# A change to a kernel

A Trainium2 kernel in Tile. Each change is traced through the code before it is run; then its result is given, and at the end why.

## The inputs

From the reference program:

~~~python
D_MODEL = 2048
BATCH = 1
SEQ = 256
DEPTH = 2
CTX_LEN = 256
GRID_W = 64
D_MIX = D_MODEL
HEAD_DIM = 128
ATTN_W = D_MIX // 2
N_HEADS = ATTN_W // HEAD_DIM
N_KV_HEADS = 2
GQA_GROUP = N_HEADS // N_KV_HEADS
KV_W = N_KV_HEADS * HEAD_DIM
POOL_W = D_MIX // 4
POOL_WINDOWS = (2, 4, 8, 16)
POOL_GROUPS = len(POOL_WINDOWS)
POOL_GC = POOL_W // POOL_GROUPS
FOURIER_W = D_MIX - ATTN_W - POOL_W
FOURIER_GROUPS = 4
FOURIER_GC = FOURIER_W // FOURIER_GROUPS
OFF_Q = 0
OFF_K = OFF_Q + ATTN_W
OFF_V = OFF_K + KV_W
OFF_POOL = OFF_V + KV_W
OFF_FOURIER = OFF_POOL + POOL_W
OFF_GATE = OFF_FOURIER + FOURIER_W
IN_W = OFF_GATE + D_MIX
Q_BLOCK = 128
ROPE_THETA = 10000.0
AXIS_ROT = HEAD_DIM // 2
EPS = 1e-6
DEPTH_2 = 1
D_MIX_2 = D_MODEL
GM_WIDTH = D_MIX_2 // 2
LRU_WIDTH = D_MIX_2 - GM_WIDTH
CHUNK = 128
GM_HEADS = 8
GM_HEAD_DIM = GM_WIDTH // GM_HEADS
LRU_HEADS = 8
LRU_BLOCK = LRU_WIDTH // LRU_HEADS
LRU_CONV = 4
LRU_C = 8.0
FFN_MULT = 3
D_FF = FFN_MULT * D_MODEL
def setup_inputs(seed=0):
    out = dict(first_inputs(seed))
    for name, value in second_inputs(seed + 1).items():
        if name != "x":
            out[name + "_2"] = value
    return out
def setup_inputs(seed=0):
    import zlib
    import numpy as np
    out = dict(_drawn_inputs(seed))
    spreads = {}
    factors = {'ctx': 3.182,
     'ada_b': 5.725,
     'norm_g': 8.0,
     'q_norm_g': 8.0,
     'k_norm_g': 8.0,
     'pool_scale': 8.0,
     'gm_v_g_2': 3.728,
     'gm_v_b_2': 21.489,
     'lru_ba_2': 24.499,
     'lru_bx_2': 8.0,
     'ffn_conv_b_2': 4.719}
    for name, (base, spread) in spreads.items():
        noise = np.random.default_rng([zlib.crc32(name.encode()), seed]).standard_normal(out[name].shape)
        drawn = base * np.exp(spread * noise) if base else spread * noise
        out[name] = __import__('jax').numpy.asarray(drawn.astype(out[name].dtype))
    for name, factor in factors.items():
        out[name] = (out[name] * factor).astype(out[name].dtype)
    return out
~~~

## The kernel

This version passes the check below. Parts that the changes do not touch are left out, as marked.

~~~python
from collections import deque
from contextlib import ExitStack, nullcontext
from functools import partial
import concourse.bass as bass
import concourse.tile as tile
from concourse import mybir
F32 = mybir.dt.float32
F32R = mybir.dt.float32r
AF = mybir.ActivationFunctionType
ALU = mybir.AluOpType
AX = mybir.AxisListType
PSUM = bass.MemoryType.PSUM
DRAM = bass.MemoryType.DRAM
P = 128
D = 2048
KT = D // P
NX = 256
NT = 512
IN_W = 4608
DFF = 6144
EPS = 1e-6
LN_EPS = 1e-5
WINDOWS = (2, 4, 8, 16)
def f(ap):
    return ap.bitcast(F32)
class Kern:
    def __init__(self, ctx, tc, a, out):
        self.tc, self.nc, self.a, self.out = tc, tc.nc, a, out
        self.pg = ctx.enter_context(tc.tile_pool(name="pg", bufs=1))
        self.ps = ctx.enter_context(tc.tile_pool(name="ps", bufs=1, space=PSUM))
        self.dr = ctx.enter_context(tc.tile_pool(name="dr", bufs=1, space=DRAM))
        self.q_slot = 0
        self.halves = {}
        self.queue, self.active = deque(), []
        self.slot, self.start_rate, self.start_acc, self.spent = 0, 0.5, 0.0, 0.0
        self.nacc = 0
        self.late = self.hot = False
    def A(self, name, dt=F32, shape=(P, 512)):
        return self.pg.tile(list(shape), dt, tag="A", bufs=48, name=name)
    def B(self, name, dt=F32, shape=(P, 512)):
        return self.pg.tile(list(shape), dt, tag="B", bufs=12, name=name)
    def C(self, name, dt=F32, shape=(P, 512)):
        return self.pg.tile(list(shape), dt, tag="C", bufs=8, name=name)
    def S(self, name, dt=F32, shape=(P, 512)):
        return self.pg.tile(list(shape), dt, tag="S", bufs=7, name=name)
    def half(self, name, i):
        if i % 2 == 0:
            self.halves[name] = self.C(name)
        return self.halves[name][:, (i % 2) * 256:(i % 2 + 1) * 256]
    def E(self, name, shape=(P, 512)):
        return self.pg.tile(list(shape), F32, tag="E", bufs=2, name=name)
    def one(self, name, shape, dt=F32, bufs=1):
        return self.pg.tile(list(shape), dt, tag=name, bufs=bufs, name=name)
    def small(self, name, shape):
        return self.pg.tile(list(shape), F32, tag="sm%d" % shape[-1], bufs=6 if shape[-1] < 64 else 2, name=name)
    BANKS = {"acc": 4, "misc": 3, "ada": 1}
    def bank(self, tag, name):
        return self.ps.tile([P, 512], F32, tag=tag, bufs=self.BANKS[tag], name=name)
    def accs(self, n, ring=None):
        if ring is None:
            ring = ["acc"] * 4 + (["ada"] if self.late else [])
        r = [self.bank(ring[(self.nacc + i) % len(ring)], "acc") for i in range(n)]
        self.nacc += n
        return r
    def misc(self, name="misc"):
        return self.bank("misc", name)
    def _issue(self, kind, src, nk, width):
        if kind == "page":
            raw = self.B("apage")
        else:
            raw = self.pg.tile([P, 1024], F32, tag="wraw", bufs=5, name="wraw")
        dst = raw[:, :width]
        if nk > 1:
            dst = dst.rearrange("p (k c) -> p k c", k=nk)
            src = src.rearrange("(k p) c -> p k c", p=P)
        self.nc.sync.dma_start(dst, src)
        return raw
    def _split(self, raw, width):
        hi = self.pg.tile([P, 1024], F32R, tag="whi", bufs=3, name="whi")
        lo = self.pg.tile([P, 1024], F32R, tag="wlo", bufs=3, name="wlo")
        with self.tc.high_priority() if self.hot else nullcontext():
            self.split(hi[:, :width], lo[:, :width], raw[:, :width])
        return hi, lo
    def execute(self, steps, ahead=3):
        plan = [r for st in steps for r in st[0]]
        ready = []
        p = nsplit = live = 0
        for reqs, fn in steps:
            n = len(reqs)
            if not n:
                fn()
                continue
            while len(ready) < min(len(plan), p + n + max(ahead, 2 * n)):
                ready.append(self._issue(*plan[len(ready)]))
            while nsplit < len(ready) and (plan[nsplit][0] != "w" or live < 3):
                if plan[nsplit][0] == "w":
                    ready[nsplit] = self._split(ready[nsplit], plan[nsplit][3])
# ... lines 98 to 104 left out
        self.flush()
    def defer(self, fn, *args):
        self.queue.append((fn, args))
    def rate(self, r):
        self.start_rate, self.start_acc = r, 0.0
    def _advance(self, item):
        try:
            item[0] = self.slot + next(item[1])
        except StopIteration:
            self.active.remove(item)
    def tick(self):
        self.slot += 1
        for item in list(self.active):
            if item[0] <= self.slot:
                self._advance(item)
        self.start_acc = min(self.start_acc + self.start_rate, 4.0)
        while self.start_acc >= 1.0 and self.queue and len(self.active) < 4:
            self.start_acc -= 1.0
            fn, args = self.queue.popleft()
            g = fn(*args)
            if g is not None:
# ... lines 126 to 128 left out
    def flush(self):
        self.until(lambda: not (self.queue or self.active))
    def until(self, cond):
        for _ in range(10000):
            if cond():
                return
            self.tick()
        raise RuntimeError("tasks that never end")
    def spend(self, us):
        self.spent += us
        while self.spent >= 1.25:
            self.spent -= 1.25
            self.tick()
    @staticmethod
    def mix_in(main, bg, first=0, per=1.0):
        out, bg, acc = [], list(bg), 0.0
        for i, st in enumerate(main):
            out.append(st)
            if i >= first:
                acc += per
                while acc >= 1.0 and bg:
                    out.append(bg.pop(0))
                    acc -= 1.0
        return out, bg
    def chunks(self, ncols, ks):
        kc = 1024 // ncols
        return [ks[i:i + kc] for i in range(0, len(ks), kc)]
    def req(self, w, c0, ncols, ch):
        return "w", w[ch[0] * P:(ch[-1] + 1) * P, c0:c0 + ncols], len(ch), len(ch) * ncols
    def mm3(self, out, lhi, llo, rhi, rlo, start, stop):
        mm = self.nc.tensor.matmul
        mm(out, lhi, rhi, start=start, stop=False)
        mm(out, lhi, rlo, start=False, stop=False)
        mm(out, llo, rhi, start=False, stop=stop)
    def proj_steps(self, w, c0, ncols, ks, body, merge):
        chs = self.chunks(ncols, ks)
        groups = [[ch] for ch in chs[:-merge]] + [chs[-merge:]]
        def step(i, chs, *ws):
            terms = [(k, kk * ncols, hi, lo) for ch, (hi, lo) in zip(chs, ws) for kk, k in enumerate(ch)]
            body(terms, i == 0, i == len(groups) - 1)
        return [([self.req(w, c0, ncols, ch) for ch in g], partial(step, i, g)) for i, g in enumerate(groups)]
    def proj_fm(self, w, c0, ncols, ks, hi, lo, n, evac, tags=None, merge=None):
        per = 512 // n
        nt = ncols // P
        banks = []
        def body(terms, first, last):
            if first:
                banks.extend(self.accs(nt // per, tags))
            for t in range(nt):
                b, i = divmod(t, per)
                dst = banks[b][:, i * n:(i + 1) * n]
                for x, (k, o, whi, wlo) in enumerate(terms):
                    cs = slice(o + t * P, o + (t + 1) * P)
                    self.mm3(dst, whi[:, cs], wlo[:, cs], hi(k), lo(k), first and x == 0 and i == 0,
                             last and x == len(terms) - 1 and i == per - 1)
                if last and i == per - 1:
                    evac(b, banks[b])
                self.spend(len(terms) * 3 * n / 2400.0)
        return self.proj_steps(w, c0, ncols, ks, body, merge or (2 if ncols == 1024 and tags is None else 1))
    def proj_tm(self, w, c0, ncols, ks, hi, lo, ntok, evac, tags=None, merge=None):
        nh = ncols // 512
        banks = []
        def body(terms, first, last):
            if first:
                banks.extend(self.accs(nh * ntok, tags))
            for h in range(nh):
                for t in range(ntok):
                    ps = banks[h * ntok + t]
                    for x, (k, o, whi, wlo) in enumerate(terms):
                        cs = slice(o + h * 512, o + (h + 1) * 512)
                        self.mm3(ps, hi(k)[:, t * P:(t + 1) * P], lo(k)[:, t * P:(t + 1) * P], whi[:, cs], wlo[:, cs],
                                 first and x == 0, last and x == len(terms) - 1)
                    if last:
                        evac(t, h, ps)
                    self.spend(len(terms) * 3 * 512 / 2400.0)
        return self.proj_steps(w, c0, ncols, ks, body, merge or (2 if ncols == 1024 and tags is None else 1))
    def split(self, hi, lo, src):
        self.nc.scalar.copy(hi, src)
        self.nc.vector.tensor_tensor(lo, src, f(hi), ALU.subtract)
    def ada_round(self, l, f0, n):
        w = self.a["ada_w"]
        kp = 512 // n
        kc = max(2, kp)
        st = {}
        def step(k0, *ws):
            nc = self.nc
            if k0 == 0:
                st["ps"] = self.bank("ada", "ada_ps")
            for kk in range(0, kc, 2):
                for j in range(4):
                    k = kk + j // 2
                    o = k % kp * n
                    nc.tensor.matmul(st["ps"][32 * j:32 * j + 32, :n], self.cstat[:, k0 + k, :],
                                     ws[k // kp * 2 + j % 2][:, o:o + n],
                                     start=k0 + kk == 0, stop=k0 + kk == KT - 2, tile_position=(0, 32 * j))
            if k0 + kc == KT:
                self.ada_sb = self.S("ada_sb")
                nc.scalar.copy(self.ada_sb[:, :n], st["ps"][:, :n])
        return [([("page", w[l, k * P:(k + kp) * P, c0:c0 + n], kp, 512)
                  for k in range(k0, k0 + kc, kp) for c0 in (f0, D + f0)], partial(step, k0)) for k0 in range(0, KT, kc)]
    def ada_finish(self, l, f0, n):
        nc = self.nc
        nb = n // P
        sb = self.ada_sb
        tp = self.misc("ada_t")
        for b in range(nb):
            nc.tensor.transpose(tp[:, b * P:(b + 1) * P], sb[:, b * P:(b + 1) * P], self.ident)
        tv = tp[:, :n].rearrange("p (b j m) -> p b j m", b=nb, m=32)
        ad = self.ad[l]
        t0 = f0 // P
        for i in range(2):
            s = slice(i * KT + t0, i * KT + t0 + nb)
            nc.vector.tensor_tensor(ad[:, s, :], tv[:, :, i, 0:2],
                                    self.adab[l][:, s].unsqueeze(2).to_broadcast([P, nb, 2]), ALU.add)
# ... lines 243 to 246 left out
    def ada_span(self, l, c0, nm):
        w = self.a["ada_w"]
        acc = []
        def step(k0, wt):
            nc = self.nc
            if k0 == 0:
                acc.append(self.E("acc0"))
                if nm == 2:
                    acc.append(self.bank("ada", "acc1"))
            for k in (k0, k0 + 1):
                x = wt[:, (k - k0) * 512:(k - k0 + 1) * 512]
                for m in range(nm):
                    cm = self.silu_c[:, m * 16 + k:m * 16 + k + 1]
                    if k == 0:
                        nc.vector.tensor_scalar(acc[m], x, cm, None, ALU.mult)
                    else:
                        nc.vector.scalar_tensor_tensor(acc[m], x, cm, acc[m], ALU.mult, ALU.add)
            if k0 == KT - 2:
                sums = []
                for m in range(nm):
                    sums.append(self.S("ada_acc"))
                    nc.scalar.copy(sums[m], acc[m])
                self.defer(self.ada_sum, l, c0, sums)
        return [([("raw", w[l, k * P:(k + 2) * P, c0:c0 + 512], 2, 1024)],
                 partial(step, k)) for k in range(0, KT, 2)]
    def ada_sum(self, l, c0, sums):
# ... lines 273 to 276 left out
        ps = self.misc("ada_ps")
# ... lines 278 to 288 left out
        t0 = c0 // P
        bias = self.adab[l][:, t0:t0 + 4].rearrange("p (j b) -> p b j", j=2)
        for m in range(nm):
            o = ad[:, t0:t0 + 4, m].rearrange("p (j b) -> p b j", j=2)
            nc.vector.tensor_tensor(o, tv[:, :, 2 * m:2 * m + 2, 0], bias, ALU.add)
        if 16 <= t0 < 32:
            ng = self.col("norm_g", l * 16 + t0 - 16, 4).unsqueeze(2).to_broadcast([P, 4, 2])
            nc.vector.scalar_tensor_tensor(self.gs[l][:, t0 - 16:t0 - 12, :], ad[:, t0:t0 + 4, :], 1.0, ng,
                                           ALU.add, ALU.mult)
    def col(self, name, i0=0, n=1):
        o = self.cmap[name] + i0
        return self.cols[:, o:o + n]
    def setup(self):
# ... lines 302 to 319 left out
        self.silu_c = th
        self.cstat = self.E("cstat", shape=(P, KT, 32))
        nc.vector.memset(self.cstat, 0.0)
        for m in range(2):
# ... lines 324 to 329 left out
    def columns(self, q, group):
        for _ in self.columns_later(q, group):
            pass
# ... lines 333 to 347 left out
    def dft_consts(self):
        nc, a = self.nc, self.a
        q = nc.gpsimd
        self.cn = self.C("cn", shape=(P, 2, 256))
        self.sn = self.C("sn", shape=(P, 2, 256))
        self.rcnt = self.one("rcnt", [P, 4, 16])
        self.ccsc = self.C("ccsc", shape=(P, 256))
        q.dma_start(self.ccsc, a["k_ccsc"])
        q.dma_start(self.rcnt, a["k_rcnt"].partition_broadcast(P))
        q.dma_start(self.cn, a["k_cn"].rearrange("(t p) m -> p t m", p=P))
        q.dma_start(self.sn, a["k_sn"].rearrange("(t p) m -> p t m", p=P))
    def setup_late(self):
# ... lines 360 to 370 left out
        for g in groups:
            self.defer(self.columns_later, q, g)
    def rope_consts(self, l):
        nc, a = self.nc, self.a
        q = nc.gpsimd
# ... lines 376 to 381 left out
        for n, sc in (("q", scale), ("k", 1.0)):
# ... lines 383 to 394 left out
            self.tab[n], self.gb[n] = t, g
    def mix_consts(self, l):
        nc, a = self.nc, self.a
        q = nc.gpsimd
# ... lines 399 to 415 left out
    def rstd_small(self, out, ss, n):
        nc = self.nc
        nc.vector.tensor_scalar(out, ss, 1.0 / n, EPS, ALU.mult, ALU.add)
        nc.gpsimd.tensor_tensor(out, out, self.nhalf[:, :out.shape[-1]], ALU.pow)
    def token_sums(self, sq, nt):
        s = self.misc("ssum")
        for t in range(nt):
            self.nc.tensor.matmul(s[:, t:t + 1], sq[:, t * P:(t + 1) * P], self.ones[:, 0:1], start=True, stop=True)
        return s[:, :nt]
    def rstd_col(self, sq, nt, n):
        s = self.token_sums(sq, nt)
        col = self.small("rs_col", (P, 4))[:, :nt]
        self.rstd_small(col, s, n)
        return col
    def rstd_tokens(self, sq, nt, n):
        return self.bcast_cols(self.rstd_col(sq, nt, n), nt)
    def bcast_cols(self, col, nt):
        nc = self.nc
        r = self.misc("rbc")
        for t in range(nt):
            b = self.small("bcw", (P, P))
            if t % 2:
                nc.scalar.activation(b, self.ident, AF.Copy, scale=col[:, t:t + 1])
            else:
                nc.vector.tensor_scalar(b, self.ident, col[:, t:t + 1], None, ALU.mult)
            nc.tensor.matmul(r[:, t * P:(t + 1) * P], self.ones, b, start=True, stop=True)
        return r
    def load_x(self):
        nc, a = self.nc, self.a
        xs = (a["x"][0], a["ctx"][0])
        ssp = self.one("ssp", [P, 4, 4])
        rs = self.one("rs0", [P, 4])
        xt = [[], [], [], []]
        for j in range(4):
            for t in range(4):
                x = self.A("xt")
                nc.sync.dma_start(x, xs[t // 2][(t % 2) * P:(t % 2 + 1) * P, j * 512:(j + 1) * 512])
                junk = self.S("junk")
                nc.scalar.activation(junk, x, AF.Square, accum_out=ssp[:, t, j:j + 1])
                xt[j].append(x)
        for k in range(KT):
            tp = self.misc("xT")
            for t in range(4):
                nc.tensor.transpose(tp[:, t * P:(t + 1) * P], xt[k // 4][t][:, k % 4 * P:(k % 4 + 1) * P], self.ident)
            self.xT.append(self.A("xT"))
            nc.vector.tensor_copy(self.xT[k], tp)
        ss = self.one("ss0", [P, 4])
        nc.vector.tensor_reduce(ss, ssp, axis=AX.X, op=ALU.add)
        self.rstd_small(rs, ss, D)
        rb = self.bcast_cols(rs, 4)
        self.rb0 = self.E("rb0")
        nc.scalar.copy(self.rb0, rb)
    def h_layer0(self, k):
        hi, lo = self.A("hhi", F32R), self.A("hlo", F32R)
        for m in range(2):
            s = slice(m * 256, (m + 1) * 256)
            self.modulate(0, k, m, self.rb0[:, s], hi[:, s], lo[:, s])
        self.h.append((hi, lo))
    def modulate(self, l, k, m, rb, hi, lo):
        nc = self.nc
        y = self.S("xn")
        sh = self.ad[l][:, k, m:m + 1]
        nc.vector.scalar_tensor_tensor(y[:, :256], self.xT[k][:, m * 256:(m + 1) * 256], self.gs[l][:, k, m:m + 1], rb,
                                       ALU.mult, ALU.mult)
        nc.scalar.activation(hi, y[:, :256], AF.Identity, bias=sh)
        nc.vector.scalar_tensor_tensor(lo, y[:, :256], sh, f(hi), ALU.add, ALU.subtract)
    def end_startup(self):
        self.hot = True
        self.in_order.__exit__(None, None, None)
    def spill_x(self, ks):
        if 0 in ks:
            self.xd = self.dr.tile([D, NT], F32, name="xd")
        dep = mybir.DependencyInfo(mybir.DependencyClass.Sync, mybir.DependencyReason.DATA)
        for k in ks:
            ins = self.nc.sync.dma_start(self.xd[k * P:(k + 1) * P, :], self.xT[k])
            self.tc.add_manual_dep(getattr(ins, "ins", ins), self.fin, dep, reason="after the startup's loads")
    def Q(self, name):
        return self.A(name) if self.l == 0 else self.B(name)
    def qk_post(self, n, t, y, nh):
        nc = self.nc
        w = nh * P
        z = self.S("qz")
        yv = y[:, :w].rearrange("p (h d) -> p h d", h=nh)
        zv = z[:, :w].rearrange("p (h d) -> p h d", h=nh)
        nc.scalar.activation(z[:, :w], y[:, :w], AF.Square)
        ss = self.small("qss", (P, 4))[:, :nh]
        nc.vector.tensor_reduce(ss, zv, axis=AX.X, op=ALU.add)
        rs = self.small("qrs", (P, 4))[:, :nh]
        self.rstd_small(rs, ss, P)
        nc.vector.tensor_tensor(yv, yv, rs.unsqueeze(2).to_broadcast([P, nh, P]), ALU.mult)
        if t >= 2:
            nc.gpsimd.tensor_tensor(yv, yv, self.gb[n].unsqueeze(1).to_broadcast([P, nh, P]), ALU.mult)
            return
        tab = self.tab[n]
        z5 = z[:, :w].rearrange("p (h x s i) -> p h x s i", h=nh, x=2, s=2)
        y5 = y[:, :w].rearrange("p (h x s i) -> p h x s i", h=nh, x=2, s=2)
        sv = tab[:, 1, t].rearrange("p (x s i) -> p x s i", x=2, s=2)
        for s in range(2):
            nc.vector.tensor_tensor(z5[:, :, :, s, :], y5[:, :, :, 1 - s, :],
                                    sv[:, :, s, :].unsqueeze(1).to_broadcast([P, nh, 2, 32]), ALU.mult)
        nc.vector.tensor_tensor(yv, yv, tab[:, 0, t].unsqueeze(1).to_broadcast([P, nh, P]), ALU.mult)
        nc.vector.tensor_tensor(y[:, :w], y[:, :w], z[:, :w], ALU.add)
    def evac_kv(self, t, ps):
        nc = self.nc
        y = self.Q("kq")
        nc.scalar.copy(y[:, 0:256], ps[:, 0:256])
        nc.scalar.copy(self.v[t // 2][:, t % 2, :], ps[:, 256:512])
        self.defer(self.k_tail, t, y)
    def k_tail(self, t, y):
        nc = self.nc
        self.qk_post("k", t, y, 2)
        yield 10
        tp = self.misc("kTp")
        for h in range(2):
            nc.tensor.transpose(tp[:, h * P:(h + 1) * P], y[:, h * P:(h + 1) * P], self.ident)
        for h in range(2):
            nc.scalar.copy(self.kT[h][:, t * P:(t + 1) * P], tp[:, h * P:(h + 1) * P])
        self.nk += 1
        self.q_slot = self.slot
    def evac_q(self, g, t, ps):
        y = self.Q("qq")
        self.nc.scalar.copy(y, ps)
        self.defer(self.q_tail, g, t, y)
    def q_tail(self, g, t, y):
        nc = self.nc
        self.qk_post("q", t, y, 4)
        yield 10
        tp = self.misc("qTp")
        for h in range(4):
            nc.tensor.transpose(tp[:, h * P:(h + 1) * P], y[:, h * P:(h + 1) * P], self.ident)
        qT = self.B("qT")
        nc.scalar.copy(qT, tp)
        self.qT[g, t] = qT
    def attention(self, g, t, h):
        nc = self.nc
        while (g, t) not in self.qT or self.nk < 4 or self.slot < self.q_slot + 2:
            yield 1
        k0, nk = (0, 512) if t < 2 else (256, 256)
        sc = self.misc("sc")
        nc.tensor.matmul(sc[:, :nk], self.qT[g, t][:, h * P:(h + 1) * P], self.kT[g][:, k0:k0 + nk], start=True, stop=True)
        mx = self.small("mx", (P, 1))
        nc.vector.tensor_reduce(mx, sc[:, :nk], axis=AX.X, op=ALU.max, negate=True)
# ... lines 558 to 560 left out
        rc = self.small("rc", (P, 1))
        nc.vector.reciprocal(rc, sm)
        nc.vector.tensor_scalar(p[:, :nk], p[:, :nk], rc, None, ALU.mult)
        yield 3
        tp = self.misc("pTp")
        for c in range(nk // P):
            nc.tensor.transpose(tp[:, c * P:(c + 1) * P], p[:, c * P:(c + 1) * P], self.ident)
        pT = self.S("pT")
        nc.scalar.copy(pT[:, :nk], tp[:, :nk])
        yield 2
        o = self.misc("pv")
        for c in range(nk // P):
            nc.tensor.matmul(o[:, :P], self.v[(k0 // P + c) // 2][:, c % 2, g * P:(g + 1) * P], pT[:, c * P:(c + 1) * P],
                             start=c == 0, stop=c == nk // P - 1)
        nc.vector.tensor_copy(self.mixed(g * 4 + h)[:, t * P:(t + 1) * P], o[:, :P])
    def pool_branch(self, gi, src, n):
        nc = self.nc
        us = []
        for s in range(n // 256):
            u = self.Q("pu")
            nc.gpsimd.memset(u[:, 0:8], 0.0)
            nc.gpsimd.memset(u[:, 264:272], 0.0)
            nc.scalar.copy(u[:, 8:264], src[:, s * 256:(s + 1) * 256])
            us.append(u)
        self.defer(self.pool_tail, gi, us, n)
    def pool_tail(self, gi, us, n):
        nc = self.nc
        win = WINDOWS[gi]
        res = self.S("pooled")
        for s, u in enumerate(us):
            cur, half = u, 1
            lo, hi = 0, 272
            while half < win:
                nw = self.S("pw_")
                a, b = (1, 0) if half == 1 else (half // 2, half // 2)
                lo, hi = lo + a, hi - b
                nc.gpsimd.tensor_tensor(nw[:, lo:hi], cur[:, lo - a:hi - a], cur[:, lo + b:hi + b], ALU.add)
                cur = nw
                half *= 2
            r = res[:, s * 256:(s + 1) * 256]
            nc.vector.scalar_tensor_tensor(r, cur[:, 8:264], 1.0 / win, u[:, 8:264], ALU.mult, ALU.subtract)
            for e, t in ((0, 0), (8, 248)):
                nc.vector.tensor_tensor(r[:, t:t + 8], cur[:, 8 + t:16 + t], self.rcnt[:, gi, e:e + 8], ALU.mult)
                nc.vector.tensor_tensor(r[:, t:t + 8], r[:, t:t + 8], u[:, 8 + t:16 + t], ALU.subtract)
        yield 10
        y = self.misc("poolmm")
        nc.tensor.matmul(y[:, :n], self.pw[:, gi, :], res[:, :n], start=True, stop=True)
        nc.scalar.activation(self.mixed(8 + gi)[:, :n], y[:, :n], AF.Copy, scale=self.col("pool_scale", self.l * 4 + gi))
    def fourier_branch(self, gi, src, n):
        u = self.mixed(12 + gi)
        self.nc.scalar.copy(u[:, :n], src)
        self.defer(self.fourier_tail, gi, u, n)
    def fourier_tail(self, gi, u, n):
        nc = self.nc
        yield 2
        for i in range(n // 256):
            zp = self.misc("fz")
            for t in range(2):
                nc.tensor.matmul(zp[:, t * 256:(t + 1) * 256], u[:, (i * 2 + t) * P:(i * 2 + t + 1) * P],
                                 self.ab[gi // 2][:, gi % 2, :], start=True, stop=True)
            z = self.S("fzs", shape=(P, 2, 256))
            nc.vector.tensor_copy(z.rearrange("p a b -> p (a b)"), zp)
            yield 3
            y = self.misc("fy")
            for t in range(2):
                nc.tensor.matmul(y[:, :256], z[:, t, 0:P], self.cn[:, t, :], start=t == 0, stop=False)
                nc.tensor.matmul(y[:, :256], z[:, t, P:2 * P], self.sn[:, t, :], start=False, stop=t == 1)
            nc.scalar.copy(self.mixed(12 + gi)[:, i * 256:(i + 1) * 256], y[:, :256])
    def gate(self, j, src, n):
        nc = self.nc
        t = self.S("th")
        nc.scalar.activation(t[:, :n], src, AF.Tanh, scale=0.5)
        nc.vector.scalar_tensor_tensor(t[:, :n], t[:, :n], 1.0, src, ALU.add, ALU.mult)
        m = self.mixed(j)[:, :n]
        nc.vector.scalar_tensor_tensor(m, t[:, :n], 0.5, m, ALU.mult, ALU.mult)
    def layer0(self):
        nc, a = self.nc, self.a
        w_in, w_out = a["w_in"][0], a["w_out"][0]
        self.nh = 0
        self.h, self.mix, self.qT, self.pr = [], [None] * KT, {}, {}
        def mixed(j):
            if self.mix[j] is None:
                self.mix[j] = self.A("mix")
            return self.mix[j]
        self.mixed = mixed
        hi = lambda k: self.h[k][0]
        lo = lambda k: self.h[k][1]
        ks = list(range(KT))
        fm = lambda c0, n, evac, **kw: self.proj_fm(w_in, c0, n, ks, hi, lo, NT, evac, **kw)
        pool = lambda b: (lambda t, ps: self.pool_branch(b + t, ps, NT))
        kvc, pc = self.chunks(512, ks), self.chunks(256, ks)
        kv = self.proj_tm(w_in, 1024, 512, ks, hi, lo, 4, lambda t, h, ps: self.evac_kv(t, ps))
        p01 = fm(1536, 256, pool(0), tags=["misc", "misc"])
        steps = []
        side, done = [], 0
        for size in [256] * 7 + [128] * 2:
            m, left = self.mix_in(self.ada_round(0, done * P, size), side[:-1], per=0.8)
            steps += m + left + side[-1:] + [([], partial(self.ada_finish, 0, done * P, size))]
            if done == 4:
                steps.append(([], partial(self.rope_consts, 0)))
            new = done + size // P
            steps += [([], partial(self.h_layer0, k)) for k in range(done, new)]
            side = [st for st, ch in list(zip(p01, pc)) + list(zip(kv, kvc)) if done <= ch[-1] < new]
            done = new
            if done == 12:
                steps.append(([], self.kv_alloc))
        ada = []
        for l, first, last in ((0, 4096, 6144), (1, 0, 4096)):
            for c0 in range(first, last, 512):
                ada += self.ada_span(l, c0, 2)
        for c0 in range(4096, 5120, 512):
            ada += self.ada_span(1, c0, 1)
        later = lambda fn, *args: ([], partial(self.defer, fn, *args))
        flush = [([], self.flush)]
        main = [([], partial(self.spill_x, range(16))), ([], self.end_startup), later(self.mix_consts, 0)] + side
        for g in range(2):
            main += self.proj_tm(w_in, g * 512, 512, ks, hi, lo, 4, lambda t, h, ps, g=g: self.evac_q(g, t, ps))
            main += [later(self.attention, g, t, h) for t in range(4) for h in range(4)]
        main.append(([], self.setup_late))
        main += fm(2048, 512, lambda t, ps: self.fourier_branch(t, ps, NT))
        main += fm(2048 - 256, 256, pool(2))
        order = list(range(8, 16)) + list(range(8))
        def prod(j):
            ph, pl = self.A("phi", F32R), self.A("plo", F32R)
            self.split(ph, pl, self.mix[j])
            self.pr[j] = (ph, pl)
        prods = [([], partial(prod, j)) for j in order]
        for g in (2, 3, 0, 1):
            if g == 0:
                main += flush
            gate = fm(2560 + g * 512, 512, lambda t, ps, g=g: self.gate(g * 4 + t, ps, NT))
            if g == 1:
                gate, _ = self.mix_in(gate, prods[:12], per=2.0)
            main += gate
        main += prods[12:]
        def reload(g):
            for k in range(g * 4, g * 4 + 4):
                self.xT[k] = self.A("xT")
                nc.gpsimd.dma_start(self.xT[k], self.xd[k * P:(k + 1) * P, :])
        def resid(k, ps, ms):
            xT = self.xT[k]
            for i, m in enumerate(ms):
                s = slice(m * 256, (m + 1) * 256)
                nc.vector.scalar_tensor_tensor(xT[:, s], ps[:, i * 256:(i + 1) * 256], self.ad[0][:, 32 + k, m:m + 1],
                                               xT[:, s], ALU.mult, ALU.add)
            if k == 0:
                self.sqa = self.E("sqa")
            s = slice(ms[0] * 256, (ms[-1] + 1) * 256)
            self.sum_sq(self.sqa[:, s], xT[:, s], k == 0)
        def evac(g, b, ps):
            resid(g * 4 + b, ps, (0, 1))
        def evac_half(m, b, ps):
            for j in range(2):
                resid(12 + b * 2 + j, ps[:, j * 256:(j + 1) * 256], (m,))
        for g in range(3):
            main.append(([], partial(reload, g)))
            main += self.proj_fm(w_out, g * 512, 512, order, lambda k: self.pr[k][0], lambda k: self.pr[k][1], NT,
                                 partial(evac, g))
            if g == 1:
                main += [([], partial(self.rope_consts, 1)), later(self.mix_consts, 1)]
        main.append(([], partial(reload, 3)))
        for m in (1, 0):
            s = slice(m * 256, (m + 1) * 256)
            main += self.proj_fm(w_out, 1536, 512, order, lambda k, s=s: self.pr[k][0][:, s],
                                 lambda k, s=s: self.pr[k][1][:, s], NX, partial(evac_half, m))
            main.append(later(self.h_layer1, m))
        n_proj = sum(1 for st in main if st[0]) - 12
        out, acc, done = [], 0.0, 0
        for st in main:
            out.append(st)
            if st[0]:
                acc += len(ada) / n_proj
                while done < len(ada) and done < acc:
                    out.append(ada[done])
                    done += 1
        return steps + out + ada[done:]
    def kv_alloc(self):
        self.kT = [self.B("kT") for _ in range(2)]
        self.v = [self.B("v", shape=(P, 2, 256)) for _ in range(2)]
        self.nk = 0
    def sum_sq(self, acc, x, first):
        nc = self.nc
        if first:
            nc.scalar.activation(acc, x, AF.Square)
            return
        n = x.shape[-1]
        sq = self.S("sqt")
        nc.scalar.activation(sq[:, :n], x, AF.Square)
        nc.gpsimd.tensor_tensor(acc, acc, sq[:, :n], ALU.add)
    def h_layer1(self, m):
        nc = self.nc
        s = slice(m * 256, (m + 1) * 256)
        yield 3
        col = self.rstd_col(self.sqa[:, s], 2, D)
        yield 2
        rb = self.bcast_cols(col, 2)
        for k in range(KT):
            self.modulate(1, k, m, rb[:, :256], self.pr[k][0][:, s], self.pr[k][1][:, s])
            if k % 2:
                yield 1
        self.nh += 1
    def begin_layer1(self):
        self.l = 1
        self.late = True
        self.qT = {}
        self.kv_alloc()
        self.mixed = lambda j: self.xT[j][:, 256:512]
        self.h = self.pr
    def layer1(self):
        nc, a = self.nc, self.a
        w_in, w_out = a["w_in"][1], a["w_out"][1]
        ks = list(range(KT))
        hi = lambda k: self.h[k][0][:, 0:256]
        lo = lambda k: self.h[k][1][:, 0:256]
        later = lambda fn, *args: ([], partial(self.defer, fn, *args))
        steps = [([], self.begin_layer1)]
        for m in (1, 0):
            sl = slice(m * 256, (m + 1) * 256)
            steps.append(([], lambda m=m: self.until(lambda: self.nh >= 2 - m)))
            steps += self.proj_tm(w_in, 1024, 512, ks, lambda k, s=sl: self.h[k][0][:, s], lambda k, s=sl: self.h[k][1][:, s],
                                  2, lambda t, h, ps, m=m: self.evac_kv(m * 2 + t, ps))
        main = []
        for g in range(2):
            main += self.proj_tm(w_in, g * 512, 512, ks, hi, lo, 2, lambda t, h, ps, g=g: self.evac_q(g, t, ps))
            main += [later(self.attention, g, t, h) for t in range(2) for h in range(4)]
        def evac_pf(b, ps):
            for j in range(2):
                i = b * 2 + j
                if i < 4:
                    self.pool_branch(i, ps[:, j * 256:(j + 1) * 256], NX)
                else:
                    self.fourier_branch(i - 4, ps[:, j * 256:(j + 1) * 256], NX)
        def evac_g(g, b, ps):
            for j in range(2):
                i = g * 8 + b * 2 + j
                self.gate(i, ps[:, j * 256:(j + 1) * 256], NX)
                self.split(self.h[i][0][:, 256:512], self.h[i][1][:, 256:512], self.mixed(i))
        main += self.proj_fm(w_in, 1536, 1024, ks, hi, lo, NX, evac_pf)
        for g in (1, 0):
            if g == 0:
                main.append(([], self.flush))
            main += self.proj_fm(w_in, 2560 + g * 1024, 1024, ks, hi, lo, NX, partial(evac_g, g))
        ada = []
        for c0 in range(5120, 6144, 512):
            ada += self.ada_span(1, c0, 1)
        main, ada = self.mix_in(main, ada, first=20, per=0.6)
        steps += main + ada
        order = list(range(8, 16)) + list(range(8))
        def evac(g, b, ps):
            for j in range(2):
                k = g * 8 + b * 2 + j
                x = self.xT[k][:, 0:256]
                nc.vector.scalar_tensor_tensor(x, ps[:, j * 256:(j + 1) * 256], self.ad[1][:, 32 + k, 0:1], x,
                                               ALU.mult, ALU.add)
                self.after_layer1(k)
        def begin_out():
            sq = self.E("sq1")
            self.sqx, self.sqy = sq[:, 0:256], sq[:, 256:512]
        steps += [([], begin_out), later(self.block2_consts)]
        for g in range(2):
            steps += self.proj_fm(w_out, g * 1024, 1024, order, lambda k: self.h[k][0][:, 256:512],
                                  lambda k: self.h[k][1][:, 256:512], NX, partial(evac, g))
        return steps
    def after_layer1(self, k):
        nc = self.nc
        x = self.xT[k][:, 0:256]
        fg = self.col("final_norm_g", k)
        nc.vector.tensor_scalar(self.xT[k][:, 256:512], x, fg, None, ALU.mult)
        self.sum_sq(self.sqx, x, k == 0)
        self.sum_sq(self.sqy, self.xT[k][:, 256:512], k == 0)
        h = self.S("h2")
        nc.vector.tensor_scalar(h[:, :256], self.xT[k][:, 256:512], self.col("norm1_g", k), None, ALU.mult)
        hi, lo = self.h[k]
        self.split(hi[:, 0:256], lo[:, 0:256], h[:, :256])
# ... lines 835 to 858 left out
    def block2_consts(self):
# ... lines 860 to 862 left out
        T = lambda n: self.one("spl_" + n, [P, 8])
# ... lines 864 to 912 left out
    def block2(self):
        nc, a = self.nc, self.a
        w_in, w_out = a["w_in_2"][0], a["w_out_2"][0]
        ks = list(range(KT))
        hi = lambda k: self.h[k][0][:, 0:256]
        lo = lambda k: self.h[k][1][:, 0:256]
        self.xr, self.yl, self.ym = [None] * 8, [None] * 8, [None] * 8
        self.vt, self.yh, self.h3 = {}, {}, []
        later = lambda fn, *args: ([], partial(self.defer, fn, *args))
        def begin():
            sqp = self.E("sqp")
            self.sqm, self.sql = sqp[:, 0:256], sqp[:, 256:512]
        steps = [([], self.flush), later(self.block2_rstd), later(begin), ([], partial(self.rate, 0.8))]
# ... lines 926 to 934 left out
        def begin_out():
            self.sq2 = self.E("sq2")[:, 0:256]
            self.x2d = self.dr.tile([NX, D], F32, name="x2d")
        steps.append(([], begin_out))
        def evac(g, b, ps):
            for j in range(2):
                self.resid2(g * 8 + b * 2 + j, ps[:, j * 256:(j + 1) * 256])
# ... lines 942 to 944 left out
        def end():
            yield 8
            rb = self.rstd_tokens(self.sq2, 2, D)
            self.r3b = self.E("r3b", shape=(P, 256))
            nc.vector.tensor_copy(self.r3b, rb[:, :256])
        steps.append(later(end))
        return steps
    def scaled(self, name, ps, r):
        x = self.S(name)
        self.nc.vector.tensor_tensor(x.rearrange("p (j t) -> p j t", j=2), ps.rearrange("p (j t) -> p j t", j=2),
                                     r.unsqueeze(1).to_broadcast([P, 2, 256]), ALU.mult)
        return x
    def lru_front(self, b, ps):
        x = self.scaled("xl", ps, self.r12b)
        for j in range(2):
            self.defer(self.lru_conv, b * 2 + j, x[:, j * 256:(j + 1) * 256])
    def lru_conv(self, i, x):
        nc = self.nc
        y = self.half("xr", i)
        cw = lambda w: self.col("lru_conv_w", w * 8 + i)
        nc.scalar.activation(y, x, AF.Identity, scale=cw(3), bias=self.col("lru_conv_b", i))
        for d in (1, 2, 3):
            nc.vector.scalar_tensor_tensor(y[:, d:], x[:, :256 - d], cw(3 - d), y[:, d:], ALU.mult, ALU.add)
        self.xr[i] = y
# ... lines 969 to 990 left out
    def lru_scan(self, i):
        nc = self.nc
        th, a, b = self.xT[i][:, 0:256], self.xT[8 + i][:, 0:256], self.xr[i]
        nc.scalar.activation(th, th, AF.Sqrt, scale=-1.0)
        nc.gpsimd.tensor_tensor(b, b, th, ALU.mult)
        nc.vector.tensor_tensor_scan(th, a, b, 0.0, ALU.mult, ALU.add)
    def lru_out(self, b, ps):
        g = self.scaled("gl", ps, self.r12b)
        self.nc.scalar.activation(g, g, AF.Gelu_apprx_tanh)
        for j in range(2):
            self.defer(self.lru_gate, b * 2 + j, g[:, j * 256:(j + 1) * 256])
    def lru_gate(self, i, g):
        nc = self.nc
        y = self.xT[i][:, 0:256]
        nc.vector.tensor_tensor(y, y, g, ALU.mult)
        self.yl[i] = y
        self.sum_sq(self.sql, y, i == 0)
    def evac_v(self, t, h, ps):
        nc = self.nc
        v = self.C("vt")
        nc.scalar.activation(v, ps, AF.Gelu_apprx_tanh, scale=self.r12[:, t:t + 1])
        self.vt[t, h] = v
    def layernorm_v(self, t):
        nc = self.nc
        st = self.small("bst", (P, 12))
# ... lines 1016 to 1027 left out
    def gm_out(self, b, ps):
        u = self.scaled("gu", ps, self.r12b)
        self.nc.scalar.activation(u, u, AF.Gelu_apprx_tanh)
        for j in range(2):
            self.gm_mix(b * 2 + j, u[:, j * 256:(j + 1) * 256])
# ... lines 1033 to 1068 left out
        hi, lo = t3[:, 0:256], t3[:, 256:512]
# ... lines 1070 to 1073 left out
    def spill_x2(self, j):
        nc = self.nc
        yield 3
        for t in range(2):
            tp = self.misc("x2t")
            for b in range(4):
                nc.tensor.transpose(tp[:, b * P:(b + 1) * P], self.xT[j * 4 + b][:, t * P:(t + 1) * P], self.ident)
            s = self.S("x2s")
            nc.scalar.copy(s, tp)
            nc.gpsimd.dma_start(self.x2d[t * P:(t + 1) * P, j * 512:(j + 1) * 512], s)
    def ffn_conv(self, i, ps):
        nc = self.nc
        xy = self.S("fxy")
        x, y = xy[:, 0:256], xy[:, 256:512]
        nc.vector.tensor_tensor(x, ps, self.r3b, ALU.mult)
        cw = lambda w: self.col("ffn_conv_w%d" % w, i)
        nc.scalar.activation(y, x, AF.Identity, scale=cw(2), bias=self.col("ffn_conv_b", i))
        for d in (1, 2):
            nc.vector.scalar_tensor_tensor(y[:, d:], x[:, :256 - d], cw(2 - d), y[:, d:], ALU.mult, ALU.add)
        return y
# ... lines 1094 to 1096 left out
        ks = list(range(KT))
        hi = lambda k: self.h3[k][0]
        lo = lambda k: self.h3[k][1]
# ... lines 1100 to 1102 left out
        def gate_tail(g, i, ps):
            y = self.ffn_conv(g * 8 + i, ps)
            ge[i] = self.half("ge", i)
            nc.scalar.activation(ge[i], y, AF.Gelu_apprx_tanh)
        def val_tail(g, i, ps):
            y = self.ffn_conv(48 + g * 8 + i, ps)
            nc.vector.tensor_tensor(y, y, ge[i], ALU.mult)
            t = self.A("act", F32R)
            self.split(t[:, 0:256], t[:, 256:512], y)
            act[g * 8 + i] = (t[:, 0:256], t[:, 256:512])
        def evac_gate(g, b, ps):
            for j in range(2):
                self.defer(gate_tail, g, b * 2 + j, ps[:, j * 256:(j + 1) * 256])
        def evac_val(g, b, ps):
            for j in range(2):
                self.defer(val_tail, g, b * 2 + j, ps[:, j * 256:(j + 1) * 256])
        steps = [([], partial(self.rate, 0.3))]
# ... lines 1120 to 1123 left out
        def begin_down():
            self.ssf = self.one("ssf", [P, 2, 4])
            for j in range(4):
                t = self.C("fg")
                nc.scalar.dma_start(t, a["final_g_2"][j * 512:(j + 1) * 512].partition_broadcast(P))
                fg.append(t)
            for t in range(2):
                for j in range(4):
                    r = self.B("x2r")
                    nc.gpsimd.dma_start(r, self.x2d[t * P:(t + 1) * P, j * 512:(j + 1) * 512])
                    res[t, j] = r
        steps.append(([], begin_down))
        def evac(j0, t, h, ps):
            j = j0 + h
            r = res[t, j]
            nc.vector.tensor_tensor(r, ps, r, ALU.add)
            junk = self.S("junk2")
            nc.scalar.activation(junk, r, AF.Square, accum_out=self.ssf[:, t, j:j + 1])
            (nc.vector if j == 3 else nc.gpsimd).tensor_tensor(r, r, fg[j], ALU.mult)
# ... lines 1143 to 1161 left out
    def run(self):
        self.l = 0
        self.xT = []
        E = mybir.EngineType
        self.in_order = self.tc.manual_schedule(engines={E.DVE, E.Pool})
        self.in_order.__enter__()
        self.setup()
        self.load_x()
        self.execute(self.layer0() + self.layer1() + self.block2() + self.ffn())
def build(tc, a, out):
    with ExitStack() as ctx:
        Kern(ctx, tc, a, out).run()
# ... lines 1174 to 1192 left out
        lo = np.clip(t - w // 2, 0, NX - 1)
        hi = np.clip(t + (w - w // 2) - 1, 0, NX - 1)
# ... lines 1195 to 1197 left out
_INS = ["x", "c", "ctx", "c_ctx", "ada_w", "ada_b", "norm_g", "w_in", "q_norm_g", "k_norm_g", "pool_w", "pool_scale",
# ... lines 1199 to 1202 left out
def kernel(**inputs):
# ... lines 1204 to 1210 left out
    for n, v in given.items():
        arrays[f"in_{n}_dram"] = v
        aps[n] = nc.dram_tensor(f"in_{n}_dram", v.shape, mybir.dt.from_np(v.dtype), kind="ExternalInput").ap()
    out = nc.dram_tensor("out_0_dram", (1, NX, D), F32, kind="ExternalOutput").ap()
# ... lines 1215 to 1219 left out
~~~

## The check

Each version is built for the chip and then run in the instruction-level simulator with its race detector on. The run must end, and the outputs must be finite and agree with the reference within bounds. A version can fail by a data race, a semaphore race, a deadlock, NaN or inf, wrong values, a read of memory that it has not written, or a refusal by the build. The simulator fills memory that was never written with NaN and refuses most reads of bytes that still belong to an earlier tile. Tile gives a tile its slot at its first write; tiles of one tag take their slots in the order in which the code first writes them, while other ready work may be reordered; a deadlock over slots is found when the kernel is built.

## Change 1, to the kernel above

~~~diff
--- before.py
+++ after.py
@@ -457,7 +457,7 @@
             tp = self.misc("xT")
             for t in range(4):
                 nc.tensor.transpose(tp[:, t * P:(t + 1) * P], xt[k // 4][t][:, k % 4 * P:(k % 4 + 1) * P], self.ident)
-            self.xT.append(self.A("xT"))
+            self.xT.append(self.A("xT") if k < 14 else self.C("xT"))
             nc.vector.tensor_copy(self.xT[k], tp)
         ss = self.one("ss0", [P, 4])
         nc.vector.tensor_reduce(ss, ssp, axis=AX.X, op=ALU.add)
@@ -515,6 +515,30 @@
                                     sv[:, :, s, :].unsqueeze(1).to_broadcast([P, nh, 2, 32]), ALU.mult)
         nc.vector.tensor_tensor(yv, yv, tab[:, 0, t].unsqueeze(1).to_broadcast([P, nh, P]), ALU.mult)
         nc.vector.tensor_tensor(y[:, :w], y[:, :w], z[:, :w], ALU.add)
+    def part_page(self, name, key, i, ps):
+        if i == 0:
+            self.parts[name, key] = self.mixed(12 + key) if name == "f" else self.Q(name)
+            self.nc.scalar.copy(self.parts[name, key], ps)
+        else:
+            y = self.parts[name, key]
+            self.nc.vector.tensor_tensor(y, ps, y, ALU.add)
+        return self.parts[name, key]
+    def part_kv(self, i, t, ps):
+        if i < 3:
+            self.part_page("kq", t, i, ps)
+            return
+        y = self.parts["kq", t]
+        self.nc.vector.tensor_tensor(y[:, 0:256], ps[:, 0:256], y[:, 0:256], ALU.add)
+        self.nc.vector.tensor_tensor(self.v[t // 2][:, t % 2, :], ps[:, 256:512], y[:, 256:512], ALU.add)
+        self.defer(self.k_tail, t, y)
+    def part_q(self, i, g, t, ps):
+        y = self.part_page("qq", (g, t), i, ps)
+        if i == 3:
+            self.defer(self.q_tail, g, t, y)
+    def part_fourier(self, i, gi, ps):
+        u = self.part_page("f", gi, i, ps)
+        if i == 3:
+            self.queue.appendleft((self.fourier_tail, (gi, u, NT)))
     def evac_kv(self, t, ps):
         nc = self.nc
         y = self.Q("kq")
@@ -582,7 +606,7 @@
             nc.gpsimd.memset(u[:, 264:272], 0.0)
             nc.scalar.copy(u[:, 8:264], src[:, s * 256:(s + 1) * 256])
             us.append(u)
-        self.defer(self.pool_tail, gi, us, n)
+        self.queue.appendleft((self.pool_tail, (gi, us, n)))
     def pool_tail(self, gi, us, n):
         nc = self.nc
         win = WINDOWS[gi]
@@ -606,6 +630,7 @@
         y = self.misc("poolmm")
         nc.tensor.matmul(y[:, :n], self.pw[:, gi, :], res[:, :n], start=True, stop=True)
         nc.scalar.activation(self.mixed(8 + gi)[:, :n], y[:, :n], AF.Copy, scale=self.col("pool_scale", self.l * 4 + gi))
+        self.npf += 1
     def fourier_branch(self, gi, src, n):
         u = self.mixed(12 + gi)
         self.nc.scalar.copy(u[:, :n], src)
@@ -626,6 +651,7 @@
                 nc.tensor.matmul(y[:, :256], z[:, t, 0:P], self.cn[:, t, :], start=t == 0, stop=False)
                 nc.tensor.matmul(y[:, :256], z[:, t, P:2 * P], self.sn[:, t, :], start=False, stop=t == 1)
             nc.scalar.copy(self.mixed(12 + gi)[:, i * 256:(i + 1) * 256], y[:, :256])
+        self.npf += 1
     def gate(self, j, src, n):
         nc = self.nc
         t = self.S("th")
@@ -636,8 +662,8 @@
     def layer0(self):
         nc, a = self.nc, self.a
         w_in, w_out = a["w_in"][0], a["w_out"][0]
-        self.nh = 0
-        self.h, self.mix, self.qT, self.pr = [], [None] * KT, {}, {}
+        self.nh = self.npf = 0
+        self.h, self.mix, self.qT, self.pr, self.parts = [], [None] * KT, {}, {}, {}
         def mixed(j):
             if self.mix[j] is None:
                 self.mix[j] = self.A("mix")
@@ -648,22 +674,29 @@
         ks = list(range(KT))
         fm = lambda c0, n, evac, **kw: self.proj_fm(w_in, c0, n, ks, hi, lo, NT, evac, **kw)
         pool = lambda b: (lambda t, ps: self.pool_branch(b + t, ps, NT))
-        kvc, pc = self.chunks(512, ks), self.chunks(256, ks)
-        kv = self.proj_tm(w_in, 1024, 512, ks, hi, lo, 4, lambda t, h, ps: self.evac_kv(t, ps))
         p01 = fm(1536, 256, pool(0), tags=["misc", "misc"])
-        steps = []
-        side, done = [], 0
-        for size in [256] * 7 + [128] * 2:
-            m, left = self.mix_in(self.ada_round(0, done * P, size), side[:-1], per=0.8)
-            steps += m + left + side[-1:] + [([], partial(self.ada_finish, 0, done * P, size))]
-            if done == 4:
-                steps.append(([], partial(self.rope_consts, 0)))
-            new = done + size // P
-            steps += [([], partial(self.h_layer0, k)) for k in range(done, new)]
-            side = [st for st, ch in list(zip(p01, pc)) + list(zip(kv, kvc)) if done <= ch[-1] < new]
-            done = new
-            if done == 12:
-                steps.append(([], self.kv_alloc))
+        def ada_chunk(f0, n, extra=()):
+            t0, nb = f0 // P, n // P
+            return (self.ada_round(0, f0, n) + [([], partial(self.ada_finish, 0, f0, n))]
+                    + [([], partial(self.h_layer0, k)) for k in range(t0, t0 + nb)] + list(extra))
+        def part(i):
+            ks = list(range(4 * i, 4 * i + 4))
+            st = self.proj_tm(w_in, 1024, 512, ks, hi, lo, 4, lambda t, h, ps: self.part_kv(i, t, ps))
+            for g in range(2):
+                st += self.proj_tm(w_in, g * 512, 512, ks, hi, lo, 4, lambda t, h, ps, g=g: self.part_q(i, g, t, ps))
+            return st + self.proj_fm(w_in, 2048, 512, ks, hi, lo, NT, partial(self.part_fourier, i)) + [p01[i]]
+        parts = [part(i) for i in range(4)]
+        steps = ada_chunk(0, 256)
+        m, left = self.mix_in(ada_chunk(256, 256), parts[0][:1], first=4, per=1.0)
+        steps += m + left + [([], partial(self.rope_consts, 0))]
+        bg = [ada_chunk(512, 256) + ada_chunk(768, 256),
+              [([], partial(self.spill_x, range(8)))] + ada_chunk(1024, 256) + ada_chunk(1280, 256),
+              [([], partial(self.spill_x, range(8, 12)))] + ada_chunk(1536, 256) + ada_chunk(1792, 128)
+              + ada_chunk(1920, 128)]
+        for i in range(3):
+            m, left = self.mix_in(parts[i][1 if i == 0 else 0:], bg[i], per=len(bg[i]) / (8.0 if i == 0 else 9.0))
+            steps += m + left
+        steps += [([], self.kv_alloc), ([], partial(self.spill_x, range(12, 16))), ([], self.end_startup)]
         ada = []
         for l, first, last in ((0, 4096, 6144), (1, 0, 4096)):
             for c0 in range(first, last, 512):
@@ -672,12 +705,9 @@
             ada += self.ada_span(1, c0, 1)
         later = lambda fn, *args: ([], partial(self.defer, fn, *args))
         flush = [([], self.flush)]
-        main = [([], partial(self.spill_x, range(16))), ([], self.end_startup), later(self.mix_consts, 0)] + side
-        for g in range(2):
-            main += self.proj_tm(w_in, g * 512, 512, ks, hi, lo, 4, lambda t, h, ps, g=g: self.evac_q(g, t, ps))
-            main += [later(self.attention, g, t, h) for t in range(4) for h in range(4)]
+        main = [later(self.mix_consts, 0)] + parts[3]
+        main += [later(self.attention, g, t, h) for g in range(2) for t in range(4) for h in range(4)]
         main.append(([], self.setup_late))
-        main += fm(2048, 512, lambda t, ps: self.fourier_branch(t, ps, NT))
         main += fm(2048 - 256, 256, pool(2))
         order = list(range(8, 16)) + list(range(8))
         def prod(j):
@@ -688,6 +718,8 @@
         for g in (2, 3, 0, 1):
             if g == 0:
                 main += flush
+            elif g == 2:
+                main.append(([], lambda: self.until(lambda: self.npf == 8)))
             gate = fm(2560 + g * 512, 512, lambda t, ps, g=g: self.gate(g * 4 + t, ps, NT))
             if g == 1:
                 gate, _ = self.mix_in(gate, prods[:12], per=2.0)
~~~

### Trace

1. Hunks in order.
 - load_x puts xT[14] and xT[15] in tag C (8 slots).
 - part_page, part_kv, part_q and part_fourier are new. They hold partial sums in 4 kq, 8 qq and 4 mix tiles (tag A, 48 slots).
 - pool_tail now enters the queue on the left, and `npf` counts pool and Fourier tails.
 - layer0 splits kv, q and Fourier into four k-quarters. The startup spills are spread out and kv_alloc moves.
 - All 32 attentions are deferred together, and an `until(npf == 8)` stands before gate g=2.

2. Are the partial sums right? part(i) uses ks 4i..4i+3. With 512 columns `chunks` gives 2 k each, so each proj call has 2 steps, and `first` starts a fresh PSUM group per call. At i=0 the bank is copied; at i=1, 2 it is added on VectorE with one PSUM input and one SBUF input, which is legal. At i=3 kv adds columns 0:256 into y and 256:512 into v, and k_tail reads y[:, :256]. q defers q_tail at i=3. Fourier offset 2048 equals OFF_FOURIER, and u is mixed(12+gi). p01 has 4 chunks of 4 k, one per part. The values close.

3. Is every h present? Part 0 needs h 0..3. Its kv runs mixed into ada_chunk(256) with first=4. That chunk's round has 8 steps, since n=256 gives kp=2, kc=2. The first kv step (k 0, 1) comes after index 4. The second (k 2, 3) comes after index 5, while h[2] and h[3] are appended only at indices 9 and 10. Does this fail with an IndexError? `parts[0][:1]` has length one, so only the k 0, 1 step is mixed in; the rest goes to `parts[0][1:]`, after the chunk. Closed. Parts 1 and 2 start after `m + left` of the preceding background. Part 3 starts after all of it.

4. Tag A. After part 0: 14 xT + 16 h (k 0..7) + 16 partials = 46. Spilling 0..7 gives 38; h 8..11 gives 46; spilling 8..11 gives 42; h 12..14 gives 48. h[15] wants 2 more while xT[12] and xT[13] await a spill that is later in the code. That spill needs only the written xT and `self.fin`. It is a ready sync DMA and sync is not in manual order, so it may move ahead of the blocked write. Where `fin` is set is left out. No fault is established.

5. Misc banks: p01 holds 2 of 3 from part 0 to part 3. ada_finish, k_tail, q_tail and Fourier each need one at a time. mix_consts is left out. B: 4 kT/v plus 8 qT is 12 of 12.

6. Do queued tasks start in time? q_tails stand ahead of the attentions, so none of the latter spins forever. Left insertion only puts pool and Fourier first; both need mix_consts, popped at about tick 1. `npf` reaches 4+4=8. In layer 1 pool tails were already ahead of the Fourier tails, so the gate there still has about 33 ticks.

7. What else shares the queue? ada_span ends with `sums.append(self.S("ada_acc"))` twice (once where nm=1) and `self.defer(self.ada_sum, l, c0, sums)`. Each queued ada_sum of a span with nm=2 therefore holds 2 of the 7 S slots at least until popped. How many can wait behind 32 attentions? Weighted steps in main: 9 (part 3) + 4 + 32 + 24 + 16 = 85, minus 12 is 73. There are 14 spans of 8 steps, 112, so 1.53 ada steps follow each. Spans end after steps 6, 11, 16, 21, 27.

8. Ticks, from part 3 at 0: a 512-column step is 4 × 1.28 us, about 4 ticks. Part 3 ends near 37, where 32 attentions enter. Span 2 ends near 46, so its ada_sum is behind all 32. Pool(2) ends near 54. Fourier and pool tails take the four active places first, so only about 6 attentions have started when `until` returns near 63. Gate 2 then begins. Span 3 ends near 75 and span 4 near 96. At rate 0.5, 33 ticks start about 16 more; roughly 8 to 10 attentions remain at 96. No flush comes before gate 0, after step 29.

9. So spans 2, 3 and 4 hold 6 S tiles while attentions are still being emitted. Each attention writes `pT = self.S("pT")` from transposes of p. p's allocation is left out; a [P,512] scratch beside the S tile pT is most plausibly S too. Then p takes the seventh slot and pT has none. p's own transposes are already done, but up to two further p tiles precede pT in tag order, since each attention yields 3 between them and one starts every 2 ticks.

10. Could ada_sum be moved ahead to free the sums? It writes `ps = self.misc("ada_ps")`, and misc tiles are first written in code order. The attention's `o = self.misc("pv")` comes first, and its matmul needs pT. pT waits for S, S for ada_sum, ada_sum's bank for pv's turn: a cycle if p lies in S.

11. Is this new? Before, with 91 weighted steps, spans ended after steps 7, 14, 20, 26, 33, and the attentions came as two batches of 16 spaced by 8 q steps. The second ada_sum popped near tick 77, before span 3 ended near 82. At most two sets waited: 4 + p, p, pT = 7 slots, exactly the bound. The change makes it 6 + 3.

12. Correction to the certainty: p's tag and part of tick are unseen, and the tick counts are rounded. The margin at step 21 is about 15 ticks, so rounding does not remove the third waiting set. Bank collisions and semaphores remain Tile's work, and no new access escapes its tracking.

13. Weighing: values, h indices and tags B and A trace clean, A relying on a spill moving forward. The standing fault is S exhaustion by ada_sum sets queued behind 32 attentions, which the build would find as a slot cycle. Forecast: a deadlock at build, with a remaining chance of passing if p is not in S.

Verdict before the run: it deadlocks (chance of passing: 39 in 100).

### Result

The version deadlocked.

~~~text
DeadlockException: Deadlock detected!
Tile phi_4965 (needed by I-4967, InstTensorCopy from kernel.py::206) is waiting for a slot of tag 'A' of pool 'pg' (bufs=48); all of that tag's slots are held by hhi_1004, hhi_1014, hhi_1278, hhi_1288, hhi_1505, hhi_1515, hhi_1774, hhi_1784, hhi_1922, hhi_2058, hhi_377, hhi_387, hhi_510, hhi_520, hhi_767, hhi_777, hlo_1005, hlo_1015, hlo_1279, hlo_1289, hlo_1506, hlo_1516, hlo_1775, hlo_1785, hlo_1923, hlo_2059, hlo_378, hlo_388, hlo_511, hlo_521, hlo_768, hlo_778, mix_2897, mix_2901, mix_3056, mix_3063, mix_3172, mix_3189, mix_3203, mix_3207, mix_3701, mix_3737, mix_3791, mix_3827, mix_908, m [cut]
Tile pT_3995 (needed by I-3996, InstTensorCopy from kernel.py::593) is waiting for a slot of tag 'S' of pool 'pg' (bufs=7); all of that tag's slots are held by ada_acc_2817, ada_acc_2819, ada_acc_3436, ada_acc_3438, ada_acc_3940, ada_acc_3942, p_3972.
Tile acc1_4377 (needed by I-4379, InstTensorScalarPtr from kernel.py::261) is waiting for a slot of tag 'ada' of pool 'ps' (bufs=1); all of that tag's slots are held by acc1_3951.
Tile wraw_4432 (needed by I-4433, InstDMACopy from kernel.py::76) is waiting for a slot of tag 'wraw' (without tag= or offset=, a tile's tag is its name) of pool 'pg' (bufs=5); all of that tag's slots are held by wraw_4274, wraw_4327, wraw_4374, wraw_4392, wraw_4426.
If the tiles on a line above must be live at the same time, raise bufs= for their tag or give some of them another tag.
  line 1247, in kernel: with tile.TileContext(nc) as tc:
~~~

## Trying a fix

Steps 7 to 10 found it: `pT_3995` waits in S while six `ada_acc` tiles and `p_3972` hold all 7 slots. Letting layer 0's `ada_sum` overtake the attentions should cure it; layer 1's keeps its place behind `columns_later`.

~~~diff
--- before.py
+++ after.py
@@ -267,5 +267,8 @@
                     sums.append(self.S("ada_acc"))
                     nc.scalar.copy(sums[m], acc[m])
-                self.defer(self.ada_sum, l, c0, sums)
+                if l == 0:
+                    self.queue.appendleft((self.ada_sum, (l, c0, sums)))
+                else:
+                    self.defer(self.ada_sum, l, c0, sums)
         return [([("raw", w[l, k * P:(k + 2) * P, c0:c0 + 512], 2, 1024)],
                  partial(step, k)) for k in range(0, KT, 2)]
~~~

Spans 1 to 4 are layer 0's, so each `ada_sum` enters at the next start and about one pair of sums stays in S beside the attentions. Span 5 ends near step 27, two steps before the flush, so few sets can gather. The lines on `phi_4965`, `acc1_4377` and `wraw_4432` look like followers of the stuck S slot. `adab[0]` already serves `ada_finish`. The remaining risk is a later slot cycle or wrong values that the deadlock hid. Chance of passing: 77 in 100.

The patched version passed the check.

The run confirms the cause: with layer 0's `ada_sum` tasks moved forward, the version passes (not run on a chip). The patch cures the fault and gives up only first-in order for them. "Span 5 ends near step 27, two steps before the flush" is off: step 26, three before. Layer 1's sums still hold S slots while queued.

## Why change 1 failed

The rule, from the section on the check: tiles of one tag are first written in code order, and the build stops on a cycle over slots. A pair of sums frees S only through its `ada_sum`, so a task that frees slots, and whose own tiles must follow the batch's in tag order (here the misc bank of step 10), may queue behind a batch that takes them only while the tag it frees has slots for both.

Before the change two batches of 16 attentions stood 8 q steps apart; likely fewer pairs waited.

On a chip. The build stops while the instructions are being ordered, so no program exists and nothing reaches a chip.

The trace in hindsight. Steps 7 to 10 decided it, and the forecast of a deadlock over S was right.

- Step 7, "after steps 6, 11, 16, 21, 27": with 112/73 they end after 5, 10, 15, 21, 26.
- Step 8, "Span 2 ends near 46" and "Span 3 ends near 75": on the trace's own ticks, about 41 and 71.
- Step 11, "91 weighted steps, spans ended after steps 7, 14, 20, 26, 33": 102 − 12 = 90, and 6, 13, 19, 25, 32. So its "span 3 ended near 82" is about 78 on the trace's own ticks, which leaves almost no margin over its 77.

Step 9 guessed p's tag, left out of the print; the message confirms S. Its further p tiles show as one held. Step 11's two-set bound for the old kernel was not tested. The doubts in steps 4 to 6 on A, misc, B and `npf` are settled by the patched version, which keeps those lines.

To carry over. When tasks are batched or reordered in a deferred queue, count the slots held by tasks queued behind the batch, such as the two `ada_acc` tiles per `ada_sum`, and add what the batch itself takes from that tag.
